# A change to a kernel

A Trainium2 kernel in Tile for eight cores. Each change is traced through the code before it is run; then its result is given, and at the end why.

## The inputs

From the reference program:

~~~python
D_MODEL = 1024
BATCH = 1
SEQ = 256
DEPTH = 2
D_MIX = D_MODEL
D_MLSTM = D_MIX // 2
D_SB = D_MIX - D_MLSTM
H_MLSTM = 4
DH_MLSTM = D_MLSTM // H_MLSTM
H_SB = 8
DH_SB = D_SB // H_SB
CONV_K = 4
MLSTM_CHUNK = 64
SB_BLOCK = 128
P_IN = 4 * D_MLSTM + 2 * H_MLSTM + 3 * D_SB
D_FF_DENSE = 2752
N_EXPERTS = 8
TOP_K = 2
D_FF_EXPERT = 3584
N_DENSE_LAYERS = (DEPTH + 1) // 2
N_MOE_LAYERS = DEPTH // 2
EPS = 1e-6
M_INIT = -1e30
kernel_name = 'hybrid_mlstm_stickbreak_moe'
_drawn_inputs = setup_float32
def setup_float32(seed: int = 0) -> dict:
    key = jax.random.key(0)
    ks = jax.random.split(key, 20)
    f32 = jnp.float32
    nrm = lambda k, shape, fan_in: jax.random.normal(k, shape, f32) * (fan_in ** -0.5)
    return {
        'x': jax.random.normal(ks[0], (BATCH, SEQ, D_MODEL), f32),
        'norm_mix_g': 1.0 + 0.02 * jax.random.normal(ks[1], (DEPTH, D_MODEL), f32),
        'w_in': nrm(ks[2], (DEPTH, D_MODEL, P_IN), D_MODEL),
        'b_igate': 0.1 * jax.random.normal(ks[3], (DEPTH, H_MLSTM), f32),
        'b_fgate': 3.0 + 3.0 * jax.random.uniform(ks[4], (DEPTH, H_MLSTM), f32),
        'conv_w': nrm(ks[5], (DEPTH, CONV_K, 2 * D_MLSTM), CONV_K),
        'conv_b': 0.02 * jax.random.normal(ks[6], (DEPTH, 2 * D_MLSTM), f32),
        'g_mlstm': 1.0 + 0.02 * jax.random.normal(ks[7], (DEPTH, D_MLSTM), f32),
        'g_sb': 1.0 + 0.02 * jax.random.normal(ks[8], (DEPTH, D_SB), f32),
        'w_out': nrm(ks[9], (DEPTH, D_MIX, D_MODEL), D_MIX),
        'norm_ffn_g': 1.0 + 0.02 * jax.random.normal(ks[10], (DEPTH, D_MODEL), f32),
        'ffn_w_gate': nrm(ks[11], (N_DENSE_LAYERS, D_MODEL, D_FF_DENSE), D_MODEL),
        'ffn_w_up': nrm(ks[12], (N_DENSE_LAYERS, D_MODEL, D_FF_DENSE), D_MODEL),
        'ffn_w_down': nrm(ks[13], (N_DENSE_LAYERS, D_FF_DENSE, D_MODEL), D_FF_DENSE),
        'w_router': nrm(ks[14], (N_MOE_LAYERS, D_MODEL, N_EXPERTS), D_MODEL),
        'moe_w_gate': nrm(ks[15], (N_MOE_LAYERS, N_EXPERTS, D_MODEL, D_FF_EXPERT), D_MODEL),
        'moe_w_up': nrm(ks[16], (N_MOE_LAYERS, N_EXPERTS, D_MODEL, D_FF_EXPERT), D_MODEL),
        'moe_w_down': nrm(ks[17], (N_MOE_LAYERS, N_EXPERTS, D_FF_EXPERT, D_MODEL), D_FF_EXPERT),
        'norm_final_g': 1.0 + 0.02 * jax.random.normal(ks[18], (D_MODEL,), f32),
    }
def setup_float32(seed=0):
    import zlib
    import numpy as np
    out = dict(_drawn_inputs(seed))
    spreads = {}
    factors = {'b_igate': 38.205,
     'conv_b': 3.439,
     'g_mlstm': 2.902,
     'norm_final_g': 8.381,
     'g_sb': 3.972,
     'norm_ffn_g': 3.289}
    for name, (base, spread) in spreads.items():
        noise = np.random.default_rng([zlib.crc32(name.encode()), seed]).standard_normal(out[name].shape)
        drawn = base * np.exp(spread * noise) if base else spread * noise
        out[name] = __import__('jax').numpy.asarray(drawn.astype(out[name].dtype))
    for name, factor in factors.items():
        out[name] = (out[name] * factor).astype(out[name].dtype)
    return out
def setup_inputs():
    return {k: jnp.asarray(v).astype(jnp.bfloat16) for k, v in setup_float32(0).items()}
~~~

## The kernel

This version passes the check below. Parts that the changes do not touch are left out, as marked.

~~~python
import math
from concourse import bass, mybir
from concourse.masks import make_identity
from concourse.kernels.custom_comms.mesh import tile_mesh_allgather_device, tile_mesh_alltoall_device
G = [list(range(8))]
C3 = ("core_a", "core_b", "hbm")
AF = mybir.ActivationFunctionType
ALU = mybir.AluOpType
BF = mybir.dt.bfloat16
F32 = mybir.dt.float32
EPS = 1e-6
# ... lines 12 to 18 stand in the diff
    return {
        "w_out": (None, None, C3),
        "ffn_w_gate": (None, None, C3),
        "ffn_w_up": (None, None, C3),
        "ffn_w_down": (None, C3, None),
        "moe_w_gate": (None, C3, None, None),
# ... lines 25 to 27 left out
def kernel(tc, ins, outs):
    nc = tc.nc
    V, S, PE, GP = nc.vector, nc.scalar, nc.tensor, nc.gpsimd
# ... lines 31 to 36 left out
    P, W, PSP = [p.__enter__() for p in pools]
    def ps(shape=(128, 512), dt=F32, tag="ps", bufs=4):
        return PSP.tile(list(shape), dt, name="ps", tag=tag, bufs=bufs)
    cnt = [0]
    def wt(shape, dt, name, bufs=1):
        return W.tile(list(shape), dt, name=name, tag=name, bufs=bufs)
    def allgather(o, i, pat="R p f -> S p R f"):
        tile_mesh_allgather_device(tc, o, i, pat, replica_groups=G)
    def gather2(*items):
        with tc.collective(replica_groups=G, shared_outs=[o[:] for o, _, _ in items], sems=len(items)) as cc:
            for sem, (o, i, pat) in zip(cc.sems, items):
                cc.remote_dma_broadcast_einops(o[:], i[:], remote_sem=sem, repeat=pat)
            for sem, (o, i, pat) in zip(cc.sems, items):
                cc.wait_inc(sem, 16, acquire=[o[:]])
    def gate(d, g, why="pace"):
        tc.add_manual_dep(
            d.ins, g.ins.name, mybir.DependencyInfo(mybir.DependencyClass.Sync, mybir.DependencyReason.DATA), reason=why
        )
    epsc = P.tile([128, 1], F32, name="epsc")
    V.memset(epsc[:], EPS)
    lneps = P.tile([128, 1], F32, name="lneps")
    V.memset(lneps[:], math.log(EPS))
    def rsq(o, i, eps=True):
        if eps:
            S.activation(o, i, AF.Ln, bias=epsc[0 : o.shape[0], :])
        else:
            S.activation(o, i, AF.Ln)
        return S.activation(o, o, AF.Exp, scale=-0.5)
# ... lines 65 to 71 stand in the diff
    NEXT = [0]
    def load_part3(b, w, after=None):
        c = slice(512 * (b % 7), 512 * (b % 7) + 512)
        if w < 2:
            t = P.tile([128, 8, 512], BF, name="mg", tag=("mg", "mu")[w], bufs=NB)
            src = ins[("moe_w_gate", "moe_w_up")[w]][0, 0, :, c].rearrange("(k p) n -> p k n", p=128)
        else:
            t = P.tile([128, 4, 1024], BF, name="md", tag="md", bufs=NB)
            src = ins["moe_w_down"][0, 0, c, :].rearrange("(k p) n -> p k n", p=128)
        h = t.shape[1] // 2
        for a in (0, h):
            d = nc.sync.dma_start(out=t[:, a : a + h], in_=src[:, a : a + h])
            if after is not None:
                gate(d, after)
        if w == 0:
            blk[b] = []
        blk[b].append(t)
    def load_next(n, after=None):
        for _ in range(n):
            load_part3(*divmod(NEXT[0], 3), after)
# ... lines 92 to 171 stand in the diff
    fu = L0.tile([128, 8, 344], BF, name="fu")
    fd = L0.tile([128, 3, 1024], BF, name="fd")
    nc.sync.dma_start(out=fg[:], in_=ins["ffn_w_gate"][0].rearrange("(k p) n -> p k n", p=128))
# ... lines 175 to 182 stand in the diff
        t = P.tile([128, 128], dt, name=name)
        GP.memset(t[:], fill_in)
        GP.affine_select(out=t[:], in_=t[:], compare_op=op, fill=fill_out, base=0, pattern=[[pat, 128]], channel_multiplier=cm)
        return t
    mask_strict = tri("mask_strict", BF, 0.0, NEG, 1, -1, ALU.is_gt)
    mask_incl = tri("mask_incl", BF, 0.0, NEG, 1, -1, ALU.is_ge)
    tri_neg = tri("tri_neg", F32, -1.0, 0.0, -1, 1, ALU.is_ge)
    tri_pos = tri("tri_pos", BF, 1.0, 0.0, 1, -1, ALU.is_gt)
    neg1 = P.tile([128, 128], F32, name="neg1")
# ... lines 192 to 204 stand in the diff
    iota_i = P.tile([128, 128], F32, name="iota_i")
    GP.iota(iota_i[:], pattern=[[1, 128]], base=0, channel_multiplier=0, allow_small_or_imprecise_dtypes=True)
# ... lines 207 to 268 stand in the diff
    pt = ps((128, 256), BF)
# ... lines 270 to 275 stand in the diff
            reason="table",
        )
        return inst
# ... lines 279 to 293 stand in the diff
        last = rsq(rb[:], pb[:, 0:256])
        if not need_rt:
            return hga, rb, last
        p2 = ps()
        for t in range(2):
            PE.matmul(p2[:, t : t + 1], lhsT=part[:, 128 * t : 128 * t + 128], rhs=inv1k[0:8, 0:1], start=True, stop=True)
        rt = wt([128, 2], F32, "rstd_t", 2)
        rsq(rt[:], p2[:, 0:2])
        return hga, rb, rt
    def mixer(l, wi, xr, rb, rt):
        def proj(o, c0, n):
# ... lines 305 to 317 stand in the diff
                PE.matmul(
# ... lines 319 to 441 stand in the diff
        allgather(mx[:], mixed[:])
        po = ps()
        for r in range(8):
            PE.matmul(po[:, 0:256], lhsT=wo[l][:, r, :], rhs=mx[:, r, :], start=(r == 0), stop=(r == 7))
        hn = wt([128, 256], F32, "hT", 2)
        tt(hn[:], po[:, 0:256], h[:], ALU.add)
# ... lines 448 to 456 stand in the diff
        for c0, w in ((0, fg), (256, fu)):
# ... lines 458 to 464 stand in the diff
        u1 = wt([128, 256], F32, "fu1", 2)
        tt(u1[0:n], pg[0:n, 256:512], rb[0:n], ALU.mult)
        tt(act[0:n, i, :], t1[0:n], u1[0:n], ALU.mult)
    order(S.preload_act_table_set(LNEXP), last)
    snd = L0.tile([128, 8, 256], BF, name="snd", tag="xt")
    rcv = L0.tile([128, 8, 256], BF, name="rcv", tag="xg")
    for r2 in range(4):
        pd = ps()
        for r in (2 * r2, 2 * r2 + 1):
            for i, (o, n) in enumerate(FFT):
                PE.matmul(
                    pd[:, 256 * (r % 2) : 256 * (r % 2) + 256], lhsT=fd[0:n, i, 128 * r : 128 * r + 128], rhs=act[0:n, i, :],
                    start=(i == 0), stop=(i == 2),
                )
        if r2 % 2:
            S.copy(snd[:, 2 * r2 : 2 * r2 + 2, :], pd[:].rearrange("p (a b) -> p a b", a=2))
        else:
            V.tensor_copy(snd[:, 2 * r2 : 2 * r2 + 2, :], pd[:].rearrange("p (a b) -> p a b", a=2))
    tile_mesh_alltoall_device(tc, rcv[:], snd[:], replica_groups=G)
    pr = ps()
    for r in range(8):
        PE.matmul(pr[:, 0:256], lhsT=iden[:], rhs=rcv[:, r, :], start=(r == 0), stop=(r == 7))
    hn = wt([128, 256], F32, "hT", 2)
    tt(hn[:], pr[:, 0:256], h[:], ALU.add)
    h = hn
    hga, rb, rt = norm_send(h, sc(c_gmix + 1))
# ... lines 491 to 514 stand in the diff
    hta = mt([128, 8, 256], BF, "hta", tag="hr")
    gather2((part, plr, "R p f -> S (R p) f"), (hta, ht, "R p f -> S p R f"))
    hz = mt([128, 2, 1024], BF, "hz")
    GP.memset(hz[:], 0.0)
    V.tensor_copy(hz[:, :, bass.ds(vpid * 128, 128)], pt[:, 256:512].rearrange("p (t f) -> p t f", t=2))
# ... lines 520 to 528 stand in the diff
    S.activation(r2t[:], plg[:, 0:64].rearrange("p (a b) -> p a b", a=2)[:, :, 8], AF.Ln, scale=1.0 / 1024, bias=epsc[:])
    S.activation(r2t[:], r2t[:], AF.Exp, scale=-0.5)
    m8 = mt([128, 2, 8], F32, "m8")
    for t in range(2):
        V.max(m8[:, t, :], lg[:, t, 0:8])
    msk = mt([128, 2], F32, "msk")
    tt(msk[:], lg[:, :, 16], m8[:, :, 1], ALU.is_ge)
    mskb = mt([128, 2], BF, "mskb")
    V.tensor_copy(mskb[:], msk[:])
    pp = ps()
    PE.matmul(pp[:, 0:2], lhsT=tri_pos[:], rhs=mskb[:], start=True, stop=False, skip_group_check=True)
    PE.matmul(pp[:, 1:2], lhsT=oneb[:, 0:128], rhs=mskb[:, 0:1], start=False, stop=True, skip_group_check=True)
    pos = mt([128, 2], F32, "pos")
    V.tensor_copy(pos[:], pp[:, 0:2])
    yt = mt([128, 2, 8, 128], BF, "yt")
    hv = hta[:].rearrange("p r (t f) -> p r t f", t=2)
    for t in range(2):
        for hf in range(2):
            o, i = yt[:, t, 4 * hf : 4 * hf + 4], hv[:, 4 * hf : 4 * hf + 4, t, :]
            if t:
                last = S.activation(o, i, AF.Copy, scale=r2t[:, t : t + 1])
            else:
                V.tensor_scalar(o, i, r2t[:, t : t + 1], None, ALU.mult)
    comb = mt([128, 2], F32, "comb")
    def combine():
        dl = mt([128, 2, 2], F32, "dl")
        tt(dl[:, 0, :], m8[:, :, 1], m8[:, :, 0], ALU.subtract)
        tt(dl[:, 1, :], lg[:, :, 16], m8[:, :, 0], ALU.subtract)
        for i in range(2):
            tt(dl[:, i, :], dl[:, i, :], r2t[:], ALU.mult)
        last = S.activation(dl[:], dl[:], AF.Exp)
        V.tensor_scalar(dl[:, 0, :], dl[:, 0, :], 1.0, None, ALU.add)
        V.reciprocal(dl[:, 0, :], dl[:, 0, :])
        tt(comb[:], dl[:, 1, :], dl[:, 0, :], ALU.mult)
        tt(comb[:], comb[:], msk[:], ALU.mult)
        return last
    def dispatch(ps_, ysel, pct):
        Pm = mt([128, 2, 128], BF, "Pm")
        Pc = mt([128, 2, 128], BF, "Pc")
        for t in range(2):
            V.tensor_scalar(Pm[:, t, :], iota_i[:], ps_[:, t : t + 1], msk[:, t : t + 1], ALU.is_equal, ALU.mult)
# ... lines 570 to 572 left out
                for t in range(2):
                    PE.matmul(pg[:, 128 * k : 128 * k + 128], lhsT=yt[:, t, 4 * q + k, :], rhs=Pm[:, t, :], start=(t == 0), stop=(t == 1))
            o = ysel[:, 4 * q : 4 * q + 4, :]
            (S.copy if q else V.tensor_copy)(o, pg[:].rearrange("p (k s) -> p k s", k=4))
        for t in range(2):
            V.tensor_scalar(Pc[:, t, :], iota_i[:], ps_[:, t : t + 1], comb[:, t : t + 1], ALU.is_equal, ALU.mult)
# ... lines 579 to 585 stand in the diff
            if first + b >= 4:
                for i in range(3):
                    load_part3(first + b, i)
            g, u, d = blk[first + b]
            for f2 in range(2):
# ... lines 591 to 599 left out
                sg = mt([128, 256], F32, "sg", 2)
                last = order(S.activation(sg[:], pg[:, 0:256], AF.Silu), last)
                ma = mt([128, 256], BF, "ma", 2)
                tt(ma[:], sg[:], pg[:, 256:512], ALU.mult)
                for i in range(2):
                    f4 = 2 * f2 + i
                    for hf in range(2):
                        PE.matmul(
                            pdn[hf][:], lhsT=ma[:, 128 * i : 128 * i + 128], rhs=d[:, f4, 512 * hf : 512 * hf + 512],
                            start=(b == 0 and f4 == 0), stop=(b == 6 and f4 == 3),
                        )
        yo = mt([128, 1024], BF, "yo")
        V.tensor_copy(yo[:, 0:512], pdn[0][:])
        last = order(S.copy(yo[:, 512:1024], pdn[1][:]), last)
        return yo, last
    ysel = mt([128, 8, 128], BF, "ysel")
    pct = mt([128, 256], BF, "pct")
    last = order(combine(), last)
    dispatch(pos, ysel, pct)
    pcn = ps()
    PE.matmul(pcn[0:1, 0:2], lhsT=oneb[:, 0:1], rhs=mskb[:], start=True, stop=True)
    cf = mt([1, 2], F32, "cf")
    V.tensor_copy(cf[:], pcn[0:1, 0:2])
    tt(cf[:, 0:1], cf[:, 0:1], cf[:, 1:2], ALU.add)
    ci = mt([1, 1], mybir.dt.int32, "ci")
    V.tensor_copy(ci[:], cf[:, 0:1])
# ... lines 626 to 632 stand in the diff
        for hf in range(2):
            po = ps()
            PE.matmul(po[:], lhsT=iden[:], rhs=hz[:, t, 512 * hf : 512 * hf + 512], start=True, stop=False)
            PE.matmul(po[:], lhsT=pct[:, 128 * t : 128 * t + 128], rhs=yo[:, 512 * hf : 512 * hf + 512], start=False, stop=True)
            (S.copy if hf else V.tensor_copy)(s2[:, t, 512 * hf : 512 * hf + 512], po[:])
    with tc.If(count > SLOTS):
        pos2 = mt([128, 2], F32, "pos2")
        V.tensor_scalar(pos2[:], pos[:], -1.0 * SLOTS, None, ALU.add)
        ysel2 = mt([128, 8, 128], BF, "ysel")
        pct2 = mt([128, 256], BF, "pct")
        dispatch(pos2, ysel2, pct2)
        yo2, _ = experts(7, ysel2, S.preload_act_table_set(SILU))
        for t in range(2):
            for hf in range(2):
                po = ps()
# ... lines 648 to 676 stand in the diff
~~~

## The check

Each version is built for the chip and then run in the instruction-level simulator with its race detector on. The run must end, and the outputs must be finite and agree with the reference within bounds. A version can fail by a data race, a semaphore race, a deadlock, NaN or inf, wrong values, a read of memory that it has not written, or a refusal by the build. The simulator fills memory that was never written with NaN and refuses most reads of bytes that still belong to an earlier tile. Tile gives a tile its slot at its first write; tiles of one tag take their slots in the order in which the code first writes them, while other ready work may be reordered; a deadlock over slots is found when the kernel is built.

## Change 1, to the kernel above

~~~diff
--- before.py
+++ after.py
@@ -12,7 +12,7 @@
 SILU = "silu_and_others"
 LNEXP = "natural_log_exp_and_others"
 NEG = -1e30
-NW = 673
+NW = 704
 FFT = [(0, 128), (128, 128), (256, 88)]
 SLOTS = 128
 def input_shard_spec():
@@ -65,7 +65,7 @@
     def tt(o, a, b, op):
         V.tensor_tensor(o, a, b, op)
     spid = nc.sync.partition_id()
-    apid = nc.scalar.partition_id()
+    gpid = nc.gpsimd.partition_id()
     vpid = nc.vector.partition_id()
     blk = [None] * 14
     NB = 4
@@ -92,80 +92,86 @@
             NEXT[0] += 1
     L0cm = tc.sbuf_pool(name="l0", bufs=1, side="right")
     L0 = L0cm.__enter__()
-    def load_win(wi, l, eng, pid):
+    def load_win(wi, l, eng, pid, after=None):
         w = ins["w_in"]
         def col(off, n):
             return w[l, :, bass.ds(off, n)].rearrange("(k p) n -> p k n", p=128)
         m = pid // 2
-        eng.dma_start(out=ifg[:, l], in_=w[l, :, 2048:2056].rearrange("(k p) n -> p k n", p=128))
-        for dst, off, n in (
-            (448, pid * 64 + 2056, 64),
-            (512, pid * 64 + 2568, 64),
-            (0, m * 128, 128),
-            (128, m * 128 + 512, 128),
-            (384, pid * 64 + 3080, 64),
-            (256, pid * 64 + 1024, 64),
-            (320, m * 256 - pid * 64 + 1088, 64),
-            (576, pid * 64 + 1536, 64),
-        ):
-            eng.dma_start(out=wi[:, :, dst : dst + n], in_=col(off, n))
+        def one(dst, off, n):
+            d = eng.dma_start(out=wi[:, :, dst : dst + n], in_=col(off, n))
+            if after is not None:
+                gate(d, after)
+        one(0, m * 128, 128)
+        one(128, m * 128 + 512, 128)
+        d = eng.dma_start(out=ifg[:, l], in_=w[l, :, 2048:2056].rearrange("(k p) n -> p k n", p=128))
+        if after is not None:
+            gate(d, after)
+        one(640, pid * 64 + 1536, 64)
+        one(448, pid * 64 + 2056, 64)
+        one(512, pid * 64 + 2568, 64)
+        one(384, pid * 64 + 3080, 64)
+        one(320, pid * 64 + 1024, 64)
+        one(256, m * 256 - pid * 64 + 1088, 64)
     nc.scalar.preload_act_table_set(LNEXP)
     ifg = P.tile([128, 2, 8, 8], BF, name="ifg")
     xt = L0.tile([128, 2, 1024], BF, name="xt", tag="xt")
     for t in range(2):
-        nc.scalar.dma_start(out=xt[:, t, :], in_=ins["x"][0, t * 128 : (t + 1) * 128, :])
+        nc.sync.dma_start(out=xt[:, t, :], in_=ins["x"][0, t * 128 : (t + 1) * 128, :])
+    rows0 = L0.tile([8, 128], BF, name="rows0")
+    nc.sync.dma_start(out=rows0[:], in_=ins["norm_mix_g"][0, :].rearrange("(k p) -> k p", p=128))
     wi0 = L0.tile([128, 8, NW], BF, name="wi0")
     wi1 = P.tile([128, 8, NW], BF, name="wi1")
-    GP.memset(wi0[:, :, 641:672], 0.0)
-    GP.memset(wi1[:, :, 641:672], 0.0)
+    V.memset(wi0[:, :, 576:640], 0.0)
+    GP.memset(wi1[:, :, 576:640], 0.0)
     load_win(wi0, 0, nc.sync, spid)
-    NROW = 40
+    NROW = 24
     rows = L0.tile([NROW, 128], BF, name="rows")
     GP.memset(rows[:], 0.0)
     smallb = P.tile([128, 16], BF, name="smallb")
     small = P.tile([128, NROW + 16], F32, name="small")
     rowb = P.tile([1, 2, 2, 128], BF, name="rowb")
     V.memset(smallb[:], 0.0)
-    apm = apid // 2
+    gpm = gpid // 2
     nrow = [0]
-    def rload(src, n, w=128):
+    def rload(src, n, w=128, o=0):
         c = nrow[0]
         nrow[0] += n
-        nc.scalar.dma_start(out=rows[c : c + n, 0:w], in_=src)
+        GP.dma_start(out=rows[c : c + n, o : o + w], in_=src)
         return c
-    c_gmix0 = rload(ins["norm_mix_g"][0, :].rearrange("(k p) -> k p", p=128), 8)
-    nc.scalar.dma_start(out=smallb[0:1, 0:2], in_=ins["b_igate"][:, bass.ds(apm, 1)].rearrange("l o -> o l"))
-    nc.scalar.dma_start(out=smallb[0:1, 2:4], in_=ins["b_fgate"][:, bass.ds(apm, 1)].rearrange("l o -> o l"))
+    GP.dma_start(out=smallb[0:1, 0:2], in_=ins["b_igate"][:, bass.ds(gpm, 1)].rearrange("l o -> o l"))
+    GP.dma_start(out=smallb[32:33, 2:4], in_=ins["b_fgate"][:, bass.ds(gpm, 1)].rearrange("l o -> o l"))
     c_cw = [[0, 0], [0, 0]]
     for j in range(2):
-        c = rload(ins["conv_w"][:, :, bass.ds(apm * 128 + 512 * j, 128)].rearrange("l t c -> (l t) c"), 8)
+        c = rload(ins["conv_w"][:, :, bass.ds(gpm * 128 + 512 * j, 128)].rearrange("l t c -> (l t) c"), 8)
         for l in range(2):
             c_cw[l][j] = c + 4 * l
-    nc.scalar.dma_start(
-        out=rowb[:], in_=ins["conv_b"].rearrange("(o l) (j c) -> o l j c", o=1, j=2)[:, :, :, bass.ds(apm * 128, 128)]
+    GP.dma_start(
+        out=rowb[:], in_=ins["conv_b"].rearrange("(o l) (j c) -> o l j c", o=1, j=2)[:, :, :, bass.ds(gpm * 128, 128)]
     )
-    c_gm = rload(ins["g_mlstm"][:, bass.ds(apid * 64, 64)], 2, 64)
-    c_gs = rload(ins["g_sb"][:, bass.ds(apid * 64, 64)], 2, 64)
-    c_gffn = rload(ins["norm_ffn_g"][:, bass.ds(apid * 128, 128)], 2)
-    c_gmix = rload(ins["norm_mix_g"][:, bass.ds(apid * 128, 128)], 2)
-    nc.scalar.dma_start(out=smallb[:, 8:16], in_=ins["w_router"][0, bass.ds(apid * 128, 128), :])
+    c_gm = rload(ins["g_mlstm"][:, bass.ds(gpid * 64, 64)], 2, 64, 64)
+    c_gs = rload(ins["g_sb"][:, bass.ds(gpid * 64, 64)], 2, 64)
+    c_gffn = rload(ins["norm_ffn_g"][:, bass.ds(gpid * 128, 128)], 2)
+    c_gmix = rload(ins["norm_mix_g"][:, bass.ds(gpid * 128, 128)], 2)
+    GP.dma_start(out=smallb[:, 8:16], in_=ins["w_router"][0, bass.ds(gpid * 128, 128), :])
     c_bi, c_bf, c_wr = NROW, NROW + 2, NROW + 8
-    def load_gfb():
-        gfb = M.tile([128, 512], BF, name="gfb")
+    def load_gfb(after):
+        gfb = M.tile([128, 256], BF, name="gfb")
         for q in range(4):
-            h = q % 2
-            nc.sync.dma_start(
+            d = nc.sync.dma_start(
                 out=gfb[32 * q : 32 * q + 32, :],
-                in_=ins["norm_final_g"][512 * h : 512 * h + 512].rearrange("(o f) -> o f", o=1).to_broadcast([32, 512]),
+                in_=ins["norm_final_g"][256 * q : 256 * q + 256].rearrange("(o f) -> o f", o=1).to_broadcast([32, 256]),
             )
+            gate(d, after)
         return gfb
-    def load_wout(l, pool):
+    def load_wout(l, pool, after=None):
         t = pool.tile([128, 8, 128], BF, name=f"wo{l}")
         for h in range(2):
-            nc.sync.dma_start(
-                out=t[64 * h : 64 * h + 64],
+            d = nc.sync.dma_start(
+                out=t[64 - 64 * h : 128 - 64 * h],
                 in_=ins["w_out"][l, 512 * h : 512 * h + 512, :].rearrange("(r p) n -> p r n", p=64),
             )
+            if after is not None:
+                gate(d, after)
         return t
     wo = [load_wout(0, L0), None]
     fg = L0.tile([128, 8, 344], BF, name="fg")
@@ -175,8 +181,7 @@
     nc.sync.dma_start(out=fu[:], in_=ins["ffn_w_up"][0].rearrange("(k p) n -> p k n", p=128))
     for i, (o, n) in enumerate(FFT):
         nc.sync.dma_start(out=fd[0:n, i, :], in_=ins["ffn_w_down"][0, o : o + n, :])
-    load_win(wi1, 1, nc.sync, spid)
-    wo[1] = load_wout(1, P)
+    load_next(1)
     iden = P.tile([128, 128], BF, name="iden")
     make_identity(nc, iden[:])
     def tri(name, dt, fill_in, fill_out, pat, cm, op):
@@ -192,13 +197,13 @@
     V.memset(neg1[:], -1.0)
     onef = P.tile([128, 128], F32, name="onef")
     V.memset(onef[:], 1.0)
-    zerof = P.tile([1, 256], F32, name="zerof")
+    zerof = P.tile([64, 256], F32, name="zerof")
     V.memset(zerof[:], 0.0)
     inv1k = P.tile([128, 128], F32, name="inv1k")
     V.memset(inv1k[:], 1.0 / 1024)
     oneb = P.tile([128, 256], BF, name="oneb")
     V.memset(oneb[:], 1.0)
-    mean128 = P.tile([128, 64], BF, name="mean128")
+    mean128 = P.tile([128, 128], BF, name="mean128")
     V.memset(mean128[:], 1.0 / 128)
     mean64 = P.tile([64, 64], BF, name="mean64")
     V.memset(mean64[:], 1.0 / 64)
@@ -207,62 +212,68 @@
     selm = P.tile([128, 32], F32, name="selm")
     V.tensor_reduce(selm[:, 0:16], iden[:].rearrange("p (r j) -> p j r", j=16), mybir.AxisListType.X, ALU.add)
     V.memset(selm[:, 16:32], 0.0)
-    selb = P.tile([128, 32], BF, name="selb")
-    V.tensor_copy(selb[:], selm[:])
+    selb = P.tile([128, 2, 32], BF, name="selb")
+    V.memset(selb[:], 0.0)
+    for t in range(2):
+        V.tensor_copy(selb[:, t, 16 * t : 16 * t + 16], selm[:, 0:16])
     sel17 = P.tile([128, 17], F32, name="sel17")
     V.tensor_copy(sel17[:, 0:16], selm[:, 0:16])
     V.tensor_copy(sel17[:, 16:17], selm[:, bass.ds(vpid, 1)])
     fsum = P.tile([128, 128], F32, name="fsum")
-    V.memset(fsum[:], 0.0)
-    for a in range(2):
-        for b in range(2):
-            for d in range(2):
-                p0, f0 = 64 * a + 32 * b, 64 * a + 32 * d
-                V.tensor_scalar(fsum[p0 : p0 + 32, f0 : f0 + 32], iden[p0 : p0 + 32, p0 : p0 + 32], 1.0 / 1024, None, ALU.mult)
+    for a in range(4):
+        for b in range(4):
+            V.tensor_scalar(
+                fsum[32 * a : 32 * a + 32, 32 * b : 32 * b + 32], iden[32 * a : 32 * a + 32, 32 * a : 32 * a + 32],
+                1.0 / 1024, None, ALU.mult,
+            )
+    def gate_cols(l, wi):
+        for j, c in enumerate((576, 608)):
+            V.tensor_copy(wi[:, :, c : c + 1], ifg[:, l, :, bass.ds(vpid // 2 + 4 * j, 1)])
+    def sc(c, p0=0, p1=128):
+        return small[p0:p1, c : c + 1]
+    g0 = P.tile([128, 8], F32, name="g0")
     pt = ps((128, 256), BF)
-    PE.transpose(pt[:, 0:NROW], rows[:], iden[0:NROW, 0:NROW])
-    V.tensor_copy(small[:, 0:NROW], pt[:, 0:NROW])
-    V.tensor_copy(small[:, NROW : NROW + 16], smallb[:])
-    def gate_cols(l, wi):
-        for j, c in enumerate((640, 672)):
-            V.tensor_copy(wi[:, :, c : c + 1], ifg[:, l, :, bass.ds(vpid // 2 + 4 * j, 1)])
-    gate_cols(0, wi0)
-    def sc(c, parts=128):
-        return small[0:parts, c : c + 1]
-    cdiag = [[[None] * 4 for _ in range(2)] for _ in range(2)]
-    for l in range(2):
-        cd = (P if l else L0).tile([128, 8, 128], BF, name=f"cd{l}")
-        for j in range(2):
-            for t in range(4):
-                V.tensor_scalar(cd[:, j * 4 + t, :], iden[:], sc(c_cw[l][j] + t), None, ALU.mult)
-                cdiag[l][j][t] = cd[:, j * 4 + t, :]
-    rw = P.tile([128, 2, 16], F32, name="rw")
-    V.memset(rw[:], 0.0)
-    V.tensor_scalar(rw[:, 0, 0:8], small[:, c_wr : c_wr + 8], sc(c_gffn + 1), None, ALU.mult)
-    V.memset(rw[:, 1, 8:9], 1.0)
+    PE.transpose(pt[:, 0:8], rows0[:], iden[0:8, 0:8])
+    V.tensor_copy(g0[:], pt[:, 0:8])
     ss = wt([128, 2], F32, "ss")
     rstd_t = wt([128, 2], F32, "rstd_t", 2)
+    rstd_b = wt([128, 256], F32, "rstd_b", 2)
     sqx = L0.tile([128, 1024], BF, name="sqx", tag="act")
-    for t in range(2):
-        S.activation(sqx[:], xt[:, t, :], AF.Square, accum_out=ss[:, t : t + 1])
-    V.tensor_scalar(ss[:], ss[:], 1.0 / 1024, None, ALU.mult)
-    rsq(rstd_t[:], ss[:])
-    rstd_b = wt([128, 256], F32, "rstd_b", 2)
+    xg = L0.tile([128, 8, 256], BF, name="xg", tag="xg")
+    S.activation(sqx[:], xt[:, 0, :], AF.Square, accum_out=ss[:, 0:1])
+    for k in range(8):
+        pt = ps((128, 256), BF)
+        for t in range(2):
+            PE.transpose(pt[:, 128 * t : 128 * t + 128], xt[:, t, 128 * k : 128 * k + 128], iden[:])
+        if k == 3:
+            S.activation(sqx[:], xt[:, 1, :], AF.Square, accum_out=ss[:, 1:2])
+        if k in (2, 4, 6):
+            S.activation(xg[:, k, :], pt[:], AF.Copy, scale=g0[:, k : k + 1])
+        else:
+            V.tensor_scalar(xg[:, k, :], pt[:], g0[:, k : k + 1], None, ALU.mult)
+    S.activation(rstd_t[:], ss[:], AF.Ln, scale=1.0 / 1024, bias=epsc[:])
+    S.activation(rstd_t[:], rstd_t[:], AF.Exp, scale=-0.5)
     pb = ps()
     for t in range(2):
         dg = wt([128, 128], F32, "dg", 2)
         V.tensor_scalar(dg[:], iden[:], rstd_t[:, t : t + 1], None, ALU.mult)
         PE.matmul(pb[:, 128 * t : 128 * t + 128], lhsT=onef[:, 0:128], rhs=dg[:], start=True, stop=True)
     V.tensor_copy(rstd_b[:], pb[:, 0:256])
-    xg = L0.tile([128, 8, 256], BF, name="xg", tag="xg")
-    for k in range(8):
+    gate_cols(0, wi0)
+    def small_columns():
         pt = ps((128, 256), BF)
-        for t in range(2):
-            PE.transpose(pt[:, 128 * t : 128 * t + 128], xt[:, t, 128 * k : 128 * k + 128], iden[:])
-        if k % 2:
-            S.activation(xg[:, k, :], pt[:], AF.Copy, scale=sc(c_gmix0 + k))
-        else:
-            V.tensor_scalar(xg[:, k, :], pt[:], sc(c_gmix0 + k), None, ALU.mult)
+        PE.transpose(pt[:, 0:NROW], rows[:], iden[0:NROW, 0:NROW])
+        V.tensor_copy(small[:, 0:NROW], pt[:, 0:NROW])
+        V.tensor_copy(small[:, NROW : NROW + 16], smallb[:])
+    small_columns()
+    cdiag = [[[None] * 4 for _ in range(2)] for _ in range(2)]
+    cds = [L0.tile([128, 8, 128], BF, name="cd0"), P.tile([128, 8, 128], BF, name="cd1")]
+    def conv_diag(l, eng):
+        for j in range(2):
+            for t in range(4):
+                eng.tensor_scalar(cds[l][:, j * 4 + t, :], iden[:], sc(c_cw[l][j] + t), None, ALU.mult)
+                cdiag[l][j][t] = cds[l][:, j * 4 + t, :]
+    conv_diag(0, V)
     xo = L0.tile([128, 2, 128], BF, name="xo")
     V.tensor_copy(xo[:], xt[:, :, bass.ds(vpid * 128, 128)])
     hT = wt([128, 256], F32, "hT", 2)
@@ -270,6 +281,8 @@
     for t in range(2):
         PE.transpose(pt[:, 128 * t : 128 * t + 128], xo[:, t, :], iden[:])
     V.tensor_copy(hT[:], pt[:])
+    rw = P.tile([128, 16], F32, name="rw")
+    rwq = P.tile([128, 16], BF, name="rwq")
     def order(inst, after):
         tc.add_manual_dep(
             inst.ins, after.ins.name, mybir.DependencyInfo(mybir.DependencyClass.NoSync, mybir.DependencyReason.SCHED_ONLY),
@@ -279,15 +292,15 @@
     def norm_send(h, gcol, need_rt=True):
         hg = wt([128, 256], BF, "hg")
         V.tensor_scalar(hg[:], h[:], gcol, None, ALU.mult)
-        sq = wt([128, 256], F32, "sqh")
+        sq = wt([128, 256], BF, "sqh")
         S.activation(sq[:], h[:], AF.Square)
         pq = ps()
-        PE.matmul(pq[0:1, 0:256], lhsT=onef[:, 0:1], rhs=sq[:], start=True, stop=True)
+        PE.matmul(pq[0:1, 0:256], lhsT=oneb[:, 0:1], rhs=sq[:], start=True, stop=True)
         sqr = wt([1, 256], F32, "sqr")
         V.tensor_copy(sqr[:], pq[0:1, 0:256])
         hga = wt([128, 8, 256], BF, "gath", 2)
         part = wt([8, 256], F32, "part")
-        gather2((part, sqr, "R p f -> S (R p) f"), (hga, hg, "R p f -> S p R f"))
+        gather2((hga, hg, "R p f -> S p R f"), (part, sqr, "R p f -> S (R p) f"))
         pb = ps()
         PE.matmul(pb[:, 0:256], lhsT=inv1k[0:8, :], rhs=part[:], start=True, stop=True)
         rb = wt([128, 256], F32, "rstd_b", 2)
@@ -305,13 +318,56 @@
             for k in range(8):
                 m = PE.matmul(o, lhsT=wi[:, k, c0 : c0 + n], rhs=xr[:, k, :], start=(k == 0), stop=(k == 7))
             return m
+        H0, H1 = slice(0, 64), slice(64, 128)
+        qn = wt([128, 2, 260], BF, "qn")
+        GP.memset(qn[:, :, 0:3], 0.0)
+        pqk = ps()
+        for j in range(2):
+            mm = proj(pqk[:, 256 * j : 256 * j + 256], 128 * j, 128)
+            if l and j == 0:
+                wo[1] = load_wout(1, P, mm)
+                load_next(3, mm)
+        for j in range(2):
+            tt(qn[:, j, 3:259], pqk[:, 256 * j : 256 * j + 256], rb[:], ALU.mult)
         po = ps()
-        mm = proj(po[0:97, 0:256], 576, 97)
+        proj(po[:, 0:256], 576, 128)
+        oif = wt([128, 256], F32, "oif")
+        tt(oif[:], po[:, 0:256], rb[:], ALU.mult)
+        fa = wt([33, 256], F32, "fa")
+        F = slice(32, 33)
+        bfc, bic = sc(c_bf + l, 32, 33), sc(c_bi + l, 0, 1)
+        S.activation(fa[F], oif[F], AF.Abs, bias=bfc)
+        S.activation(fa[F], fa[F], AF.Exp, scale=-1.0)
+        S.activation(fa[F], fa[F], AF.Ln, bias=1.0)
+        mn = wt([33, 256], F32, "mn")
+        V.tensor_scalar(mn[F], oif[F], bfc, 0.0, ALU.add, ALU.min)
+        tt(mn[F], mn[F], fa[F], ALU.subtract)
+        pc = ps()
+        for j in range(2):
+            for t in range(4):
+                PE.matmul(pc[:, 256 * j : 256 * j + 256], lhsT=cdiag[l][j][t], rhs=qn[:, j, t : t + 256], start=(t == 0), stop=False)
+            PE.matmul(pc[:, 256 * j : 256 * j + 256], lhsT=rowb[:, l, j, :], rhs=oneb[0:1, :], start=False, stop=True)
         psb = ps()
         proj(psb[:, 0:256], 448, 128)
-        pqk = ps()
-        proj(pqk[:, 0:256], 0, 128)
-        proj(pqk[:, 256:512], 128, 128)
+        Fr = wt([1, 256], F32, "Fr")
+        V.tensor_tensor_scan(Fr[:], mn[F], zerof[F], 0.0, ALU.add, ALU.add)
+        sbq = wt([64, 256], BF, "sbq")
+        sbk = wt([64, 256], BF, "sbk")
+        V.scalar_tensor_tensor(sbq[:], psb[H0, 0:256], 0.125, rb[H0], ALU.mult, ALU.mult)
+        tt(sbk[:], psb[H1, 0:256], rb[H1], ALU.mult)
+        z = ps()
+        PE.matmul(z[:, 0:256], lhsT=sbk[:, 0:128], rhs=sbq[:], start=True, stop=False, skip_group_check=True)
+        PE.matmul(z[:, 256:384], lhsT=sbk[:, 128:256], rhs=sbq[:, 128:256], start=False, stop=False, skip_group_check=True)
+        PE.matmul(z[:, 0:128], lhsT=iden[:], rhs=mask_strict[:], start=False, stop=False, skip_group_check=True)
+        PE.matmul(z[:, 256:384], lhsT=iden[:], rhs=mask_strict[:], start=False, stop=True, skip_group_check=True)
+        ec = wt([128, 512], F32, "ec")
+        S.activation(ec[:], pc[:], AF.Exp, scale=-1.0)
+        S.activation(ec[:], ec[:], AF.Ln, bias=1.0)
+        S.activation(ec[:], ec[:], AF.Exp, scale=-1.0)
+        ar = wt([1, 256], F32, "ar")
+        V.scalar_tensor_tensor(ar[:], oif[0:1], bic, Fr[:], ALU.add, ALU.subtract)
+        Gr = wt([1, 256], F32, "Gr")
+        V.tensor_tensor_scan(Gr[:], ar[:], ar[:], -3.0e38, ALU.max, ALU.max)
         pv = ps()
         for t in range(2):
             for k in range(8):
@@ -319,123 +375,76 @@
                     pv[:, 256 * t : 256 * t + 192], lhsT=xr[:, k, 128 * t : 128 * t + 128], rhs=wi[:, k, 256:448],
                     start=(k == 0), stop=(k == 7),
                 )
-        if l:
-            load_next(5, mm)
-        fr = wt([1, 256], F32, "fr")
-        tt(fr[:], po[96:97, 0:256], rb[96:97, :], ALU.mult)
-        ir = wt([1, 256], F32, "ir")
-        tt(ir[:], po[64:65, 0:256], rb[64:65, :], ALU.mult)
-        fa = wt([1, 256], F32, "fa")
-        bfc, bic = sc(c_bf + l, 1), sc(c_bi + l, 1)
-        S.activation(fa[:], fr[:], AF.Abs, bias=bfc)
-        S.activation(fa[:], fa[:], AF.Exp, scale=-1.0)
-        S.activation(fa[:], fa[:], AF.Ln, bias=1.0)
-        mn = wt([1, 256], F32, "mn")
-        V.tensor_scalar(mn[:], fr[:], bfc, 0.0, ALU.add, ALU.min)
-        tt(mn[:], mn[:], fa[:], ALU.subtract)
-        Fr = wt([1, 256], F32, "Fr")
-        V.tensor_tensor_scan(Fr[:], mn[:], zerof[:], 0.0, ALU.add, ALU.add)
-        ar = wt([1, 256], F32, "ar")
-        V.scalar_tensor_tensor(ar[:], ir[:], bic, Fr[:], ALU.add, ALU.subtract)
-        Gr = wt([1, 256], F32, "Gr")
-        V.tensor_tensor_scan(Gr[:], ar[:], ar[:], -3.0e38, ALU.max, ALU.max)
-        ng = wt([1, 256], F32, "ng")
-        V.tensor_scalar(ng[:], Gr[:], -1.0, None, ALU.mult)
-        nm = wt([1, 256], F32, "nm")
-        tt(nm[:], ng[:], Fr[:], ALU.subtract)
-        sbq = wt([64, 256], BF, "sbq")
-        sbk = wt([64, 256], BF, "sbk")
-        V.scalar_tensor_tensor(sbq[:], psb[0:64, 0:256], 0.125, rb[0:64, :], ALU.mult, ALU.mult)
-        tt(sbk[:], psb[64:128, 0:256], rb[64:128, :], ALU.mult)
-        z = ps()
-        PE.matmul(z[:, 0:256], lhsT=sbk[:, 0:128], rhs=sbq[:], start=True, stop=False, skip_group_check=True)
-        PE.matmul(z[:, 256:384], lhsT=sbk[:, 128:256], rhs=sbq[:, 128:256], start=False, stop=False, skip_group_check=True)
-        PE.matmul(z[:, 0:128], lhsT=iden[:], rhs=mask_strict[:], start=False, stop=False, skip_group_check=True)
-        PE.matmul(z[:, 256:384], lhsT=iden[:], rhs=mask_strict[:], start=False, stop=True, skip_group_check=True)
+        qk = wt([128, 512], BF, "qk")
+        tt(qk[:], pc[:], ec[:], ALU.mult)
         za = wt([128, 384], F32, "za")
         S.activation(za[:], z[:, 0:384], AF.Abs)
         S.activation(za[:], za[:], AF.Exp, scale=-1.0)
         S.activation(za[:], za[:], AF.Ln, bias=1.0)
         sp = wt([128, 384], F32, "sp")
         V.scalar_tensor_tensor(sp[:], z[:, 0:384], 0.0, za[:], ALU.max, ALU.add)
-        PE.matmul(z[:, 0:256], lhsT=tri_neg[:], rhs=sp[:, 0:256], start=False, stop=False, skip_group_check=True)
-        PE.matmul(z[:, 256:384], lhsT=tri_neg[:], rhs=sp[:, 256:384], start=False, stop=False, skip_group_check=True)
-        PE.matmul(z[:, 128:256], lhsT=neg1[:], rhs=sp[:, 256:384], start=False, stop=True, skip_group_check=True)
-        aT = wt([128, 384], BF, "aT")
-        S.activation(aT[:], z[:, 0:384], AF.Exp)
-        vm = wt([128, 2, 192], BF, "vm")
-        for t in range(2):
-            V.tensor_scalar(vm[:, t, :], pv[:, 256 * t : 256 * t + 192], rt[:, t : t + 1], None, ALU.mult)
-        qn = wt([128, 2, 260], BF, "qn")
-        V.memset(qn[:, :, 0:3], 0.0)
-        for j in range(2):
-            tt(qn[:, j, 3:259], pqk[:, 256 * j : 256 * j + 256], rb[:], ALU.mult)
-        pc = ps()
-        for j in range(2):
-            for t in range(4):
-                PE.matmul(pc[:, 256 * j : 256 * j + 256], lhsT=cdiag[l][j][t], rhs=qn[:, j, t : t + 256], start=(t == 0), stop=False)
-            PE.matmul(pc[:, 256 * j : 256 * j + 256], lhsT=rowb[:, l, j, :], rhs=oneb[0:1, :], start=False, stop=True)
-        ec = wt([128, 512], F32, "ec")
-        S.activation(ec[:], pc[:], AF.Exp, scale=-1.0)
-        qk = wt([128, 512], BF, "qk")
-        S.activation(ec[:], ec[:], AF.Ln, bias=1.0)
-        S.activation(ec[:], ec[:], AF.Exp, scale=-1.0)
-        tt(qk[:], pc[:], ec[:], ALU.mult)
+        pS = ps()
+        PE.matmul(pS[:, 0:256], lhsT=qk[:, 256:384], rhs=qk[:, 0:256], start=True, stop=True)
+        PE.matmul(pS[:, 256:384], lhsT=qk[:, 384:512], rhs=qk[:, 128:256], start=True, stop=True)
         pac = ps()
         for t in range(2):
             PE.matmul(pac[:, t : t + 1], lhsT=ar[:, 128 * t : 128 * t + 128], rhs=onef[0:1, 0:1], start=True, stop=True)
         ac = wt([128, 2], F32, "ac")
         V.tensor_copy(ac[:], pac[:, 0:2])
         pd = ps()
-        PE.matmul(pd[:, 0:256], lhsT=onef[0:1, 0:128], rhs=ng[:], start=True, stop=False, skip_group_check=True)
-        PE.matmul(pd[:, 256:384], lhsT=onef[0:1, 0:128], rhs=ng[:, 128:256], start=False, stop=False, skip_group_check=True)
+        PE.matmul(pd[:, 0:256], lhsT=neg1[0:1, :], rhs=Gr[:], start=True, stop=False, skip_group_check=True)
+        PE.matmul(pd[:, 256:384], lhsT=neg1[0:1, :], rhs=Gr[:, 128:256], start=False, stop=False, skip_group_check=True)
         PE.matmul(pd[:, 0:128], lhsT=iden[:], rhs=mask_incl[:], start=False, stop=False, skip_group_check=True)
         PE.matmul(pd[:, 256:384], lhsT=iden[:], rhs=mask_incl[:], start=False, stop=True, skip_group_check=True)
         wd = wt([128, 384], F32, "wd")
         S.activation(wd[:, 0:256], pd[:, 0:256], AF.Exp, bias=ac[:, 0:1])
         S.activation(wd[:, 256:384], pd[:, 256:384], AF.Exp, bias=ac[:, 1:2])
-        pm = ps()
-        PE.matmul(pm[:, 0:256], lhsT=onef[0:1, 0:128], rhs=nm[:], start=True, stop=True)
-        em = wt([64, 256], F32, "em")
-        S.activation(em[:], pm[0:64, 0:256], AF.Exp, scale=2.0, bias=lneps[0:64, :])
-        pS = ps()
-        PE.matmul(pS[:, 0:256], lhsT=qk[:, 256:384], rhs=qk[:, 0:256], start=True, stop=True)
-        PE.matmul(pS[:, 256:384], lhsT=qk[:, 384:512], rhs=qk[:, 128:256], start=True, stop=True)
         sw = wt([128, 384], BF, "sw")
         V.scalar_tensor_tensor(sw[:], pS[:, 0:384], 128.0 ** -0.5, wd[:], ALU.mult, ALU.mult)
-        phs = ps()
-        PE.matmul(phs[0:64, 0:256], lhsT=vm[:, 0, 128:192], rhs=aT[:, 0:256], start=True, stop=False)
-        PE.matmul(phs[0:64, 128:256], lhsT=vm[:, 1, 128:192], rhs=aT[:, 256:384], start=False, stop=True)
-        sqs = wt([64, 256], BF, "sqs")
-        S.activation(sqs[:], phs[0:64, 0:256], AF.Square)
-        pms = ps()
-        PE.matmul(pms[0:64, 0:256], lhsT=mean64[:], rhs=sqs[:], start=True, stop=True)
-        rs = wt([64, 256], F32, "rs")
-        rsq(rs[:], pms[0:64, 0:256])
-        mixed = wt([128, 256], BF, "mixed")
-        V.scalar_tensor_tensor(mixed[64:128, :], phs[0:64, 0:256], sc(c_gs + l, 64), rs[:], ALU.mult, ALU.mult)
+        vm = wt([128, 2, 192], BF, "vm")
+        for t in range(2):
+            S.activation(vm[:, t, :], pv[:, 256 * t : 256 * t + 192], AF.Copy, scale=rt[:, t : t + 1])
         pn = ps()
         PE.matmul(pn[:, 0:256], lhsT=vm[:, 0, 0:128], rhs=sw[:, 0:256], start=True, stop=False)
         PE.matmul(pn[:, 128:256], lhsT=vm[:, 1, 0:128], rhs=sw[:, 256:384], start=False, stop=True)
         pden = ps()
         PE.matmul(pden[:, 0:256], lhsT=oneb[:, 0:128], rhs=sw[:, 0:256], start=True, stop=False)
         PE.matmul(pden[:, 128:256], lhsT=oneb[:, 0:128], rhs=sw[:, 256:384], start=False, stop=True)
+        PE.matmul(z[:, 0:256], lhsT=tri_neg[:], rhs=sp[:, 0:256], start=False, stop=False, skip_group_check=True)
+        PE.matmul(z[:, 256:384], lhsT=tri_neg[:], rhs=sp[:, 256:384], start=False, stop=False, skip_group_check=True)
+        PE.matmul(z[:, 128:256], lhsT=neg1[:], rhs=sp[:, 256:384], start=False, stop=True, skip_group_check=True)
         sqn = wt([128, 256], BF, "sqn")
         S.activation(sqn[:], pn[:, 0:256], AF.Square)
+        aT = wt([128, 384], BF, "aT")
+        S.activation(aT[:], z[:, 0:384], AF.Exp)
+        phs = ps()
+        PE.matmul(phs[H0, 0:256], lhsT=vm[:, 0, 128:192], rhs=aT[:, 0:256], start=True, stop=False)
+        PE.matmul(phs[H0, 128:256], lhsT=vm[:, 1, 128:192], rhs=aT[:, 256:384], start=False, stop=True)
+        pm = ps()
+        PE.matmul(pm[:, 0:256], lhsT=neg1[0:1, :], rhs=Gr[:], start=True, stop=False)
+        PE.matmul(pm[:, 0:256], lhsT=neg1[0:1, :], rhs=Fr[:], start=False, stop=True)
+        em = wt([128, 256], F32, "em")
+        S.activation(em[H1], pm[H1, 0:256], AF.Exp, scale=2.0, bias=lneps[H1])
         pmn = ps()
-        PE.matmul(pmn[0:64, 0:256], lhsT=mean128[:], rhs=sqn[:], start=True, stop=True)
-        dd = wt([64, 256], F32, "dd")
-        S.activation(dd[:], pden[0:64, 0:256], AF.Square, scale=EPS ** 0.5)
-        tt(dd[:], dd[:], em[:], ALU.max)
-        tt(dd[:], dd[:], pmn[0:64, 0:256], ALU.add)
-        rsq(dd[:], dd[:], eps=False)
-        og = wt([64, 256], F32, "og")
-        tt(og[:], po[0:64, 0:256], rb[0:64, :], ALU.mult)
-        S.activation(og[:], og[:], AF.Exp, scale=-1.0)
-        V.tensor_scalar(og[:], og[:], 1.0, None, ALU.add)
-        V.reciprocal(og[:], og[:])
-        V.scalar_tensor_tensor(dd[:], pn[0:64, 0:256], sc(c_gm + l, 64), dd[:], ALU.mult, ALU.mult)
-        tt(mixed[0:64, :], dd[:], og[:], ALU.mult)
+        PE.matmul(pmn[:, 0:256], lhsT=mean128[:], rhs=sqn[:], start=True, stop=True)
+        dd = wt([128, 256], F32, "dd")
+        S.activation(dd[H1], pden[H1, 0:256], AF.Square, scale=EPS ** 0.5)
+        S.activation(oif[H1], oif[H1], AF.Exp, scale=-1.0)
+        S.activation(oif[H1], oif[H1], AF.Ln, bias=1.0)
+        sqs = wt([64, 256], BF, "sqs")
+        S.activation(sqs[:], phs[H0, 0:256], AF.Square)
+        pms = ps()
+        PE.matmul(pms[H0, 0:256], lhsT=mean64[:], rhs=sqs[:], start=True, stop=True)
+        tt(dd[H1], dd[H1], em[H1], ALU.max)
+        tt(dd[H1], dd[H1], pmn[H1, 0:256], ALU.add)
+        S.activation(dd[H1], dd[H1], AF.Ln)
+        rs = wt([64, 256], F32, "rs")
+        rsq(rs[:], pms[H0, 0:256])
+        V.scalar_tensor_tensor(dd[H1], dd[H1], -0.5, oif[H1], ALU.mult, ALU.subtract)
+        S.activation(dd[H1], dd[H1], AF.Exp)
+        mixed = wt([128, 256], BF, "mixed")
+        V.scalar_tensor_tensor(mixed[H0], phs[H0, 0:256], sc(c_gs + l, 0, 64), rs[:], ALU.mult, ALU.mult)
+        V.scalar_tensor_tensor(mixed[H1], pn[H1, 0:256], sc(c_gm + l, 64, 128), dd[H1], ALU.mult, ALU.mult)
         return mixed
     def out_proj(l, mixed, h):
         mx = wt([128, 8, 256], BF, "gath", 2)
@@ -448,9 +457,13 @@
         return hn
     mixed = mixer(0, wi0, xg, rstd_b, rstd_t)
     h = out_proj(0, mixed, hT)
+    conv_diag(1, GP)
+    GP.memset(rw[:], 0.0)
+    GP.tensor_scalar(rw[:, 0:8], small[:, c_wr : c_wr + 8], sc(c_gffn + 1), None, ALU.mult)
+    GP.memset(rwq[:], 0.0)
+    GP.memset(rwq[:, 8:9], 1.0)
     hga, rb, last = norm_send(h, sc(c_gffn), False)
     last = order(S.preload_act_table_set(SILU), last)
-    gate_cols(1, wi1)
     act = L0.tile([128, 3, 256], BF, name="act", tag="act")
     for i, (o, n) in enumerate(FFT):
         pg = ps()
@@ -458,7 +471,7 @@
             for k in range(8):
                 mm = PE.matmul(pg[0:n, c0 : c0 + 256], lhsT=w[:, k, o : o + n], rhs=hga[:, k, :], start=(k == 0), stop=(k == 7))
                 if (i, c0, k) == (0, 0, 0):
-                    load_next(1, mm)
+                    load_win(wi1, 1, nc.sync, spid, mm)
         t1 = wt([128, 256], F32, "ft1", 2)
         tt(t1[0:n], pg[0:n, 0:256], rb[0:n], ALU.mult)
         last = order(S.activation(t1[0:n], t1[0:n], AF.Silu), last)
@@ -491,24 +504,26 @@
     L0cm.__exit__(None, None, None)
     Mcm = tc.sbuf_pool(name="moe", bufs=1, side="right")
     M = Mcm.__enter__()
+    gate_cols(1, wi1)
     mixed = mixer(1, wi1, hga, rb, rt)
     h = out_proj(1, mixed, h)
     def mt(shape, dt, name, bufs=1, tag=None):
         return M.tile(list(shape), dt, name=name, tag=tag or name, bufs=bufs)
-    sq = mt([128, 256], F32, "sqh")
+    sq = mt([128, 256], BF, "sqh")
     S.activation(sq[:], h[:], AF.Square)
     hb = mt([128, 2, 256], BF, "hb")
     V.tensor_scalar(hb[:, 0, :], h[:], sc(c_gffn + 1), None, ALU.mult)
     V.tensor_copy(hb[:, 1, :], h[:])
     pl = ps()
-    PE.matmul(pl[0:16, 0:256], lhsT=rw[:, 0, :], rhs=h[:], start=True, stop=False)
-    PE.matmul(pl[0:16, 0:256], lhsT=rw[:, 1, :], rhs=sq[:], start=False, stop=True)
+    PE.matmul(pl[0:16, 0:256], lhsT=rw[:], rhs=h[:], start=True, stop=False)
+    PE.matmul(pl[0:16, 0:256], lhsT=rwq[:], rhs=sq[:], start=False, stop=True)
     plr = mt([16, 256], F32, "plr")
     V.tensor_copy(plr[:], pl[0:16, 0:256])
     pt = ps((128, 512), BF)
     for j in range(2):
         for t in range(2):
-            PE.transpose(pt[:, 256 * j + 128 * t : 256 * j + 128 * t + 128], hb[:, j, 128 * t : 128 * t + 128], iden[:])
+            src = hb[:, j, :].rearrange("p (s t i) -> p t s i", t=2, i=16)[:, t] if j else hb[:, j, 128 * t : 128 * t + 128]
+            PE.transpose(pt[:, 256 * j + 128 * t : 256 * j + 128 * t + 128], src, iden[:])
     ht = mt([128, 256], BF, "ht")
     S.copy(ht[:], pt[:, 0:256])
     part = mt([128, 256], F32, "lpart")
@@ -520,9 +535,9 @@
     plg = ps()
     for t in range(2):
         lastmm = PE.matmul(plg[:, 32 * t : 32 * t + 17], lhsT=part[:, 128 * t : 128 * t + 128], rhs=sel17[:], start=True, stop=True)
-    load_next(1, lastmm)
-    gfb = load_gfb()
-    load_next(12 - NEXT[0])
+    load_next(2, lastmm)
+    gfb = load_gfb(lastmm)
+    load_next(12 - NEXT[0], lastmm)
     lg = mt([128, 2, 32], F32, "lg")
     V.tensor_copy(lg[:, :, 0:17], plg[:, 0:64].rearrange("p (a b) -> p a b", a=2)[:, :, 0:17])
     r2t = mt([128, 2], F32, "r2t")
@@ -579,7 +594,7 @@
         pt = ps((128, 256), BF)
         for t in range(2):
             PE.transpose(pt[:, 128 * t : 128 * t + 128], Pc[:, t, :], iden[:])
-        V.tensor_copy(pct[:], pt[:])
+        V.tensor_copy(pct[:].rearrange("p (t s i) -> p t s i", t=2, i=16), pt[:].rearrange("p (s t i) -> p t s i", t=2, i=16))
     def experts(first, ysel, last):
         pdn = [ps(tag="acc", bufs=2) for _ in range(2)]
         for b in range(7):
@@ -626,7 +641,6 @@
     count = nc.values_load(ci[0:1, 0:1], min_val=0, max_val=256, skip_runtime_bounds_check_because="a count of 256 tokens")
     last = order(S.preload_act_table_set(SILU), last)
     yo, last = experts(0, ysel, last)
-    order(S.preload_act_table_set(LNEXP), last)
     s2 = mt([128, 2, 1024], BF, "s2")
     r2 = mt([128, 2, 1024], BF, "r2", tag="hr")
     for t in range(2):
@@ -648,29 +662,29 @@
                 PE.matmul(po[:], lhsT=pct2[:, 128 * t : 128 * t + 128], rhs=yo2[:, 512 * hf : 512 * hf + 512], start=True, stop=True)
                 o = s2[:, t, 512 * hf : 512 * hf + 512]
                 tt(o, po[:], o, ALU.add)
-        S.preload_act_table_set(LNEXP)
     tile_mesh_alltoall_device(tc, r2[:], s2[:], "R (S p) t f -> S (R p) t f", replica_groups=G)
     pf = ps()
-    for t in range(2):
-        for hf in range(2):
-            q = 32 * (2 * t + hf)
-            PE.matmul(pf[q : q + 32, :], lhsT=selb[:], rhs=r2[:, t, 512 * hf : 512 * hf + 512], start=True, stop=True, tile_position=(0, q))
-    fsq = mt([128, 512], BF, "fsq")
+    for q in range(4):
+        for t in range(2):
+            PE.matmul(
+                pf[32 * q : 32 * q + 32, 0:256], lhsT=selb[:, t, :], rhs=r2[:, t, 256 * q : 256 * q + 256],
+                start=(t == 0), stop=(t == 1), tile_position=(0, 32 * q),
+            )
+    S.preload_act_table_set(LNEXP)
+    fsq = mt([128, 256], BF, "fsq")
     fss = mt([128, 1], F32, "fss")
-    S.activation(fsq[:], pf[:], AF.Square, accum_out=fss[:])
+    S.activation(fsq[:], pf[:, 0:256], AF.Square, accum_out=fss[:])
     pfs = ps()
     PE.matmul(pfs[:, 0:1], lhsT=fsum[:], rhs=fss[:], start=True, stop=True)
     frs = mt([128, 1], F32, "frs")
     rsq(frs[:], pfs[:, 0:1])
-    yf = mt([128, 512], BF, "yf")
-    V.scalar_tensor_tensor(yf[:], pf[:], frs[:], gfb[:], ALU.mult, ALU.mult)
-    fin = mt([128, 8, 512], BF, "fin")
+    yf = mt([128, 256], BF, "yf")
+    V.scalar_tensor_tensor(yf[:], pf[:, 0:256], frs[:], gfb[:], ALU.mult, ALU.mult)
+    fin = mt([128, 8, 256], BF, "fin")
     allgather(fin[:], yf[:])
-    for t in range(2):
-        for hf in range(2):
-            q = 32 * (2 * t + hf)
-            dst = out[0, 128 * t : 128 * t + 128, 512 * hf : 512 * hf + 512].rearrange("(r j) f -> j r f", j=16)
-            (nc.sync if hf else nc.scalar).dma_start(out=dst, in_=fin[q : q + 16, :, :])
+    for q in range(4):
+        dst = out[0, :, 256 * q : 256 * q + 256].rearrange("(r p) f -> p r f", p=32)
+        (nc.sync if q % 2 else nc.scalar).dma_start(out=dst, in_=fin[32 * q : 32 * q + 32, :, :])
     Mcm.__exit__(None, None, None)
     for p in reversed(pools):
         p.__exit__(None, None, None)
~~~

### Trace

1. Hunks in diff order.
 - `NW` 673 to 704. `apid` becomes `gpid`.
 - `load_win`: new column order, optional `gate`. `x` moves to the sync queue; new `rows0`; `NROW` 24; small loads move to GP; `smallb[32:33, 2:4]`; `c_gm` at column 64.
 - `gfb` becomes [128, 256]; `load_wout` swaps halves; wi1 and wo1 load later.
 - `zerof`, `mean128`, `selb`, `fsum` change shape or content.
 - Prologue: `g0`, rstd, `cds`, `small_columns`. `norm_send`: `sqh` in BF, gather order swapped.
 - Mixer: reordered, with gates on rows 0 and 32 and the mLSTM half on rows 64-127.
 - `conv_diag(1, GP)` and `rw`/`rwq` on GP; prefetch counts change.
 - Tail: token permutation in `hz` and `pct`, `pf` in 256-column quarters, LNEXP preload after the If, four output DMAs.

2. Are all 704 columns of wi written before `proj(po[:, 0:256], 576, 128)` reads 576..703? The `one` calls cover 0-127, 128-255, 640-703, 448-511, 512-575, 384-447, 320-383 and 256-319. The memset covers 576-639, and `gate_cols` writes 576 and 608. The cover is complete. po row 0 is the input gate, row 32 the forget gate, and rows 64-127 the output gate. `ifg[:, l]` is loaded in `load_win`, before each `gate_cols` in code order.

3. Value order: 320 holds `pid * 64 + 1024`, the core's own half, and 256 the other half. Thus pn rows 64-127 are the own half, matching `mixed[H1]`. The stick-breaking values at 384 land in `vm[..., 128:192]` and phs rows 0-63, matching `mixed[H0]`. `load_wout` with h=0 (mLSTM rows of w_out) writes partitions 64-127, and h=1 writes 0-63. These agree.

4. Small parameters: rows are 8+8 conv, then 16-17 gm, 18-19 gs, 20-21 gffn, 22-23 gmix, which is 24 = `NROW`. The gm rows sit in columns 64-127, so after the transpose `sc(c_gm + l, 64, 128)` reads them. Unused bytes come from `GP.memset(rows[:], 0.0)`. The forget bias at partition 32 is copied with `smallb[:]` and read by `sc(c_bf + l, 32, 33)`. `g0` replaces the eight dropped rows and is written before its uses. Visible uses of `apid` and `c_gmix0` are gone; omitted lines cannot be checked for them.

5. Do partition starts obey the VectorE rule? The Trainium skill's VectorE page warns of a possible hang after two SBUF tensor inputs starting in different quadrants. The scan uses `mn[F]` and `zerof[F]`, both at 32; zerof now has 64 partitions. `ar` takes `oif[0:1]` and Fr, both at 0. The dd operations take dd, em and oif, all at 64. sbk has one PSUM and one SBUF input. No pair crosses quadrants.

6. PSUM slots: tag `ps` has four. Counting in code order, is a fifth slot ever demanded?
 - pqk ends at the qn operations, po at oif, psb at sbk.
 - At pv the live set is pc, z, pv. qk releases pc.
 - At pac: z, pv, pS, pac = 4. `ac` releases pac.
 - At pd: z, pv, pS, pd = 4. Then wd, sw and vm release pd, pS and pv.
 - After aT releases z: phs, pn, pden live; pm makes 4 and em releases it.
 - pmn makes 4 again; the dd Square releases pden before pms.
 The maximum is four, with each release reachable from earlier code. No cycle follows. A strict ring would have pd wait for z; here slots likely come from a free pool.

7. Accumulation flags: z starts once at 0:256; 256:384 is first written with cleared bits, and later matmuls accumulate with `start=False`. pm accumulates -G and -F under one start, equal to the former nm. pS has two starts in one bank; the second clears bits only, and the first region is not accumulated again. The PSUM page's has_written rule closes this.

8. Algebra: `dd = -0.5*ln(d) - ln(1+exp(-o))`, then Exp, gives rsqrt times sigmoid. em is `exp(2*pm + ln eps)` on H1, where pm fills 128 rows. mean128 is widened so pmn has H1 rows. No unwritten half of dd, em or oif is read. `scale=1.0 / 1024, bias=epsc` reproduces the initial norm.

9. Matmul operands: rw with h is F32/F32, rwq with sq is BF/BF, oneb with the BF sqh matches. The BF squares carry small independent rounding into a mean. Logits still use F32, so the top-2 comparison is not made coarser.

10. Prefetch: `load_next` counts are 1, 3, 2, then 12-6 = 6. Twelve parts fill four blocks, and `first + b >= 4` loads the others. The gated sync DMAs wait for a projection matmul, FFN's first matmul or lastmm. The weights those matmuls need stand earlier on the queue: fg, fu, fd precede wi1; wi1 precedes wo1. No wait cycle is visible. `conv_diag(1, GP)` and rw come before mixer 1; SBUF operands are legal on GP.

11. Token permutation: can hz, pct and output disagree? For j=1 the source `"p (s t i) -> p t s i"[:, t]` puts token 32s+16t+i on partition 16s+i of half t. pct is written at (t, s, i) from token (s, t, i), the same map; pct2 passes through the same `dispatch`. The alltoall gives core S its 16 partitions from every R. `selb[:, t, 16t:16t+16]` sums those into pf row 32q+16t+i, with the other 16 rows receiving zero from that t. Output `"(r p) f -> p r f", p=32` stores row p of core r as token 32r+p. They match, for q=0 through q=3.

12. Is the strided transpose input legal? `src` is [128, 8, 16] with steps 32 and 1, one partition dimension at dim 0, giving 128 columns. The SBUF page allows later dims as element steps. Whether the transpose helper insists on a two-dimensional input is not shown; this remains a modest risk.

13. pf: each quarter writes its own 32-partition column tile with start at t=0 and stop at t=1. Zero regions are per quadrant, so quarters do not clear each other. fsum now sums the four quarters of a row: block entries are identity/1024 for all a, b. gfb rows 32q hold `norm_final_g[256q:256q+256]`. All consistent.

14. Table preload: could LNEXP move ahead of the Silu work? It stands after `tc.If`, whose block is scheduled as a discrete unit, and the If itself reloads SILU. But this preload has no `order` edge, so it is not shown that it stays behind the Silu work or that Ln in the tail finds LNEXP loaded.

15. Gather order: in `gather2` both the sends and the waits zip the same items with the same semaphores; swapping them swaps both sides. The parts still carry their own acquire.

16. Space: oif and rows0 are added, but fr, ir, ng, nm, og and half of sqh go; the moe pool loses more. Growth is small.

17. No fault was established. The riskiest new access is the strided transpose feeding hz; its ordering is closed by the matching pct rearrange and `p=32` output view, while builder acceptance is the residual doubt. The forecast is a pass.

Verdict before the run: it passes the check (chance of passing: 79 in 100).

### Result

The version was refused by the build.

~~~text
AssertionError: matmul: the stationary operand (lhsT) lowers to [[512, 128], [32, 8], [1, 16]], which must be a [K, M] pattern with exactly one free dimension (got 3 dims including the partition dim); slice or rearrange lhsT so its free dims merge (the compiler back end: "RHS AP can only have one free dimension")
~~~

## Trying a fix

Step 12 of the trace left this open as a risk; the build settles it. `PE.transpose` passes its data input as the stationary operand. `hb` is [128, 2, 256], so [512, 128] in the message is its partition dimension. For j=1 the new `src` takes one t of `"p (s t i) -> p t s i"`: eight s blocks 32 elements apart, [32, 8], of sixteen adjacent tokens, [1, 16]. Since 32 is not 16, the two free dims cannot merge, and `lhsT` may have only one. The line `src = ... if j else ...` set it off. A repair can keep the token order and give the transpose 128 adjacent columns. The copy that fills `hb[:, 1, :]` already touches every token and takes strided patterns, so the permutation fits there. `pct` is permuted by such a copy before its contiguous slices serve as `lhsT`; no other printed stationary operand has the slip.

~~~diff
--- before.py
+++ after.py
@@ -514,5 +514,5 @@
     hb = mt([128, 2, 256], BF, "hb")
     V.tensor_scalar(hb[:, 0, :], h[:], sc(c_gffn + 1), None, ALU.mult)
-    V.tensor_copy(hb[:, 1, :], h[:])
+    V.tensor_copy(hb[:, 1, :].rearrange("p (t s i) -> p t s i", t=2, i=16), h[:].rearrange("p (s t i) -> p t s i", t=2, i=16))
     pl = ps()
     PE.matmul(pl[0:16, 0:256], lhsT=rw[:], rhs=h[:], start=True, stop=False)
@@ -523,6 +523,5 @@
     for j in range(2):
         for t in range(2):
-            src = hb[:, j, :].rearrange("p (s t i) -> p t s i", t=2, i=16)[:, t] if j else hb[:, j, 128 * t : 128 * t + 128]
-            PE.transpose(pt[:, 256 * j + 128 * t : 256 * j + 128 * t + 128], src, iden[:])
+            PE.transpose(pt[:, 256 * j + 128 * t : 256 * j + 128 * t + 128], hb[:, j, 128 * t : 128 * t + 128], iden[:])
     ht = mt([128, 256], BF, "ht")
     S.copy(ht[:], pt[:, 0:256])
~~~

Both transposes now read 128 adjacent columns. The copy puts token 32s+16t+i at column 128t+16s+i, the map that `pct` and the output view use, and the printed code reads `hb[:, 1, :]` nowhere else. No tile, slot or byte is added. The copy's pattern has the same dims as the one for `pct`. The remaining risk is a second fault behind the build refusal, in the reordered mixer or the tail; the recount of four PSUM slots speaks against a deadlock. Chance of passing: 82 in 100.

The patched version passed the check.

The run confirms that the build accepts the contiguous slice and that the outputs agree with the reference; the patched version was not run on a chip. It was run with both hunks together, so neither is proven alone. The patch cures the fault for the check: the permutation moves from the transpose's operand into the copy, and no part of the change is given up.

## Why change 1 failed

The deciding rule comes from the build's message: a matmul's stationary operand may have one free dimension, and a transpose's data is lowered to that operand. Before the change every transpose in the printed lines took contiguous columns, `hb[:, j, 128 * t : 128 * t + 128]` among them, so its free pattern was one dimension already.

On a chip. The build refuses this version, so no program exists and nothing reaches a chip.

On a chip. The build refuses this version, so no program exists and nothing reaches a chip.

The trace in hindsight. Step 12 went wrong. It asked the right question, "Is the strided transpose input legal?", and computed the right pattern, "[128, 8, 16] with steps 32 and 1". It then rested on the SBUF rule that later dims are element steps. That rule says which partition is addressed; it does not say how many free dimensions a stationary operand may have. The risk was left "modest" although the line is built on every schedule.

The Trainium skill's TensorE page says that a transpose is a MATMUL with the data as one operand. From there the trace could have asked whether 8 blocks of 16 at step 32 merge to 128. The stationary limit itself is taken from the message, so the trace could have sharpened the doubt that step 12 raised but not settled it.

Step 11's token maps hold, and the patched version keeps them. Step 10's "then 12-6 = 6" is right: 1 + 3 + 2 leaves 6. Step 17 named this access as the riskiest, yet closed its ordering only, and forecast a pass.

To carry over. When a change passes a rearranged slice as `lhsT` of a matmul or as the data of a TensorE transpose, write its step and count pairs and check that the free dims merge into one, because a transpose's data also lowers to the stationary operand of a matmul; correct token order does not make the pattern legal.
